# A change to a kernel

A Trainium2 kernel in Tile for eight cores. Each change is traced through the code before it is run; then its result is given, and at the end why.

## The reference

~~~python
import math
import jax, jax.numpy as jnp
from jax import lax
import numpy as np
D_MODEL = 1024
BATCH = 1
SEQ = 256
DEPTH = 2
N_MIXERS = 2
N_CONV_LAYERS = (DEPTH + N_MIXERS - 1) // N_MIXERS
N_ATTN_LAYERS = DEPTH // N_MIXERS
CONV_WIDTH = 3
N_HEADS = 16
N_KV_HEADS = 4
HEAD_DIM = D_MODEL // N_HEADS
GROUP = N_HEADS // N_KV_HEADS
WINDOW = 128
BLOCK = 128
NEG_INF = -1e30
N_BUCKETS = 32
MAX_DISTANCE = 128
PEER_HEADS = 8
N_KEYS = 128
N_EXPERTS = N_KEYS * N_KEYS
PEER_TOPK = 16
QUERY_DIM = 256
SUB_DIM = QUERY_DIM // 2
PEER_CHUNK = 128
RMS_EPS = 1e-6
kernel_name = "hybrid_conv_swa_peer_encoder"
def _rmsnorm(x, g):
    xf = x.astype(jnp.float32)
    y = xf * lax.rsqrt(jnp.mean(xf * xf, axis=-1, keepdims=True) + RMS_EPS)
    return (y * g.astype(jnp.float32)).astype(x.dtype)
def _short_conv_mixer(x, w_in, w_conv, w_out):
    gate_b, gate_c, h = jnp.split(x @ w_in, 3, axis=-1)
    y = lax.conv_general_dilated(
        gate_c * h, w_conv[:, None, :].astype(h.dtype),
        window_strides=(1,), padding=((CONV_WIDTH // 2, CONV_WIDTH // 2),),
        dimension_numbers=("NWC", "WIO", "NWC"), feature_group_count=D_MODEL)
    return (gate_b * y) @ w_out
def _t5_bucket(rel):
    half = N_BUCKETS // 2
    max_exact = half // 2
    ret = jnp.where(rel > 0, half, 0)
    n = jnp.abs(rel)
    nf = jnp.maximum(n, 1).astype(jnp.float32)
    large = max_exact + (jnp.log(nf / max_exact) / math.log(MAX_DISTANCE / max_exact)
                         * (half - max_exact)).astype(jnp.int32)
    large = jnp.minimum(large, half - 1)
    return ret + jnp.where(n < max_exact, n, large)
def _windowed_gqa(x, w_qkv, sink, w_o, rel_bias):
    bsz, s, _ = x.shape
    nb = s // BLOCK
    qkv = x @ w_qkv
    q = qkv[..., :N_HEADS * HEAD_DIM].reshape(bsz, nb, BLOCK, N_KV_HEADS, GROUP, HEAD_DIM)
    k = qkv[..., N_HEADS * HEAD_DIM:(N_HEADS + N_KV_HEADS) * HEAD_DIM].reshape(bsz, s, N_KV_HEADS, HEAD_DIM)
    v = qkv[..., (N_HEADS + N_KV_HEADS) * HEAD_DIM:].reshape(bsz, s, N_KV_HEADS, HEAD_DIM)
    def band(t):
        tp = jnp.pad(t, ((0, 0), (BLOCK, BLOCK), (0, 0), (0, 0)))
        tb = tp.reshape(bsz, nb + 2, BLOCK, N_KV_HEADS, HEAD_DIM)
        return jnp.concatenate([tb[:, :-2], tb[:, 1:-1], tb[:, 2:]], axis=2)
    kw, vw = band(k), band(v)
    scores = jnp.einsum("bnqhgd,bnkhd->bnhgqk", q, kw).astype(jnp.float32) / math.sqrt(HEAD_DIM)
    qi = jnp.arange(BLOCK)[:, None]
    kj = jnp.arange(3 * BLOCK)[None, :]
    rel = kj - BLOCK - qi
    bias = rel_bias[_t5_bucket(rel)].astype(jnp.float32)
    bias = jnp.transpose(bias, (2, 0, 1)).reshape(N_KV_HEADS, GROUP, BLOCK, 3 * BLOCK)
    kpos = jnp.arange(nb)[:, None] * BLOCK - BLOCK + jnp.arange(3 * BLOCK)[None, :]
    valid = (jnp.abs(rel) <= WINDOW)[None] & ((kpos >= 0) & (kpos < s))[:, None, :]
    logits = jnp.where(valid[None, :, None, None], scores + bias, NEG_INF)
    sink_logit = jnp.broadcast_to(sink.astype(jnp.float32).reshape(N_KV_HEADS, GROUP, 1, 1),
                                  logits.shape[:-1] + (1,))
    probs = jax.nn.softmax(jnp.concatenate([logits, sink_logit], axis=-1), axis=-1)[..., :-1]
    out = jnp.einsum("bnhgqk,bnkhd->bnqhgd", probs.astype(vw.dtype), vw)
    return out.reshape(bsz, s, N_HEADS * HEAD_DIM) @ w_o
def _peer(xn, w_q, subkeys, u_tab, v_tab):
    bsz, s, d = xn.shape
    t = xn.reshape(-1, d)
    n_tok = t.shape[0]
    q = (t @ w_q).reshape(n_tok, PEER_HEADS, 2, SUB_DIM)
    sc = jnp.einsum("thpd,hpnd->thpn", q, subkeys).astype(jnp.float32)
    sv, si = lax.top_k(sc, PEER_TOPK)
    cand = (sv[:, :, 0, :, None] + sv[:, :, 1, None, :]).reshape(n_tok, PEER_HEADS, PEER_TOPK * PEER_TOPK)
    cidx = (si[:, :, 0, :, None] * N_KEYS + si[:, :, 1, None, :]).reshape(n_tok, PEER_HEADS, PEER_TOPK * PEER_TOPK)
    top_v, pos = lax.top_k(cand, PEER_TOPK)
    idx = jnp.take_along_axis(cidx, pos, axis=-1)
    g = jax.nn.softmax(top_v, axis=-1)
    n_chunks = n_tok // PEER_CHUNK
    n_sel = PEER_HEADS * PEER_TOPK
    def expert_block(args):
        xc, ic, gc = args
        u = jnp.take(u_tab, ic, axis=0)
        h = jnp.einsum("cd,ced->ce", xc, u)
        a = gc.astype(xc.dtype) * jax.nn.gelu(h, approximate=False)
        return jnp.einsum("ce,ced->cd", a, jnp.take(v_tab, ic, axis=0))
    out = lax.map(expert_block, (t.reshape(n_chunks, PEER_CHUNK, d),
                                 idx.reshape(n_chunks, PEER_CHUNK, n_sel),
                                 g.reshape(n_chunks, PEER_CHUNK, n_sel)))
    return out.reshape(bsz, s, d)
def setup_float32(seed: int = 0) -> dict:
    key = jax.random.key(0)
    ks = jax.random.split(key, 20)
    D = D_MODEL
    nrm = lambda k, shape, scale: jax.random.normal(k, shape, jnp.float32) * scale
    qkv_cols = (N_HEADS + 2 * N_KV_HEADS) * HEAD_DIM
    return {
        "x": nrm(ks[0], (BATCH, SEQ, D), 1.0),
        "conv_norm_g": 1.0 + nrm(ks[1], (N_CONV_LAYERS, D), 0.02),
        "conv_w_in": nrm(ks[2], (N_CONV_LAYERS, D, 3 * D), D ** -0.5),
        "conv_w": nrm(ks[3], (N_CONV_LAYERS, CONV_WIDTH, D), CONV_WIDTH ** -0.5),
        "conv_w_out": nrm(ks[4], (N_CONV_LAYERS, D, D), D ** -0.5),
        "attn_norm_g": 1.0 + nrm(ks[5], (N_ATTN_LAYERS, D), 0.02),
        "attn_w_qkv": nrm(ks[6], (N_ATTN_LAYERS, D, qkv_cols), D ** -0.5),
        "attn_sink": nrm(ks[7], (N_ATTN_LAYERS, N_HEADS), 0.5),
        "attn_w_o": nrm(ks[8], (N_ATTN_LAYERS, N_HEADS * HEAD_DIM, D), (N_HEADS * HEAD_DIM) ** -0.5),
        "rel_bias": nrm(ks[9], (N_BUCKETS, N_HEADS), 0.1),
        "ffn_norm_g": 1.0 + nrm(ks[10], (DEPTH, D), 0.02),
        "peer_w_q": nrm(ks[11], (DEPTH, D, PEER_HEADS * QUERY_DIM), D ** -0.5),
        "peer_subkeys": nrm(ks[12], (DEPTH, PEER_HEADS, 2, N_KEYS, SUB_DIM), SUB_DIM ** -0.5),
        "peer_u": nrm(ks[13], (DEPTH, N_EXPERTS, D), D ** -0.5),
        "peer_v": nrm(ks[14], (DEPTH, N_EXPERTS, D), D ** -0.5),
        "final_norm_g": 1.0 + nrm(ks[15], (D,), 0.02),
    }
def reference_float32(x, conv_norm_g, conv_w_in, conv_w, conv_w_out, attn_norm_g, attn_w_qkv,
              attn_sink, attn_w_o, rel_bias, ffn_norm_g, peer_w_q, peer_subkeys,
              peer_u, peer_v, final_norm_g):
    for i in range(DEPTH):
        j = i // N_MIXERS
        if i % N_MIXERS == 0:
            x = x + _short_conv_mixer(_rmsnorm(x, conv_norm_g[j]), conv_w_in[j], conv_w[j], conv_w_out[j])
        else:
            x = x + _windowed_gqa(_rmsnorm(x, attn_norm_g[j]), attn_w_qkv[j], attn_sink[j],
                                  attn_w_o[j], rel_bias)
        x = x + _peer(_rmsnorm(x, ffn_norm_g[i]), peer_w_q[i], peer_subkeys[i], peer_u[i], peer_v[i])
    return _rmsnorm(x, final_norm_g)
_drawn_inputs = setup_float32
def setup_float32(seed=0):
    import zlib
    import numpy as np
    out = dict(_drawn_inputs(seed))
    spreads = {}
    factors = {'attn_norm_g': 8.0,
     'attn_sink': 8.0,
     'rel_bias': 7.997,
     'ffn_norm_g': 8.0,
     'peer_w_q': 3.693,
     'peer_subkeys': 3.701,
     'peer_u': 4.061,
     'peer_v': 3.651,
     'final_norm_g': 2.877}
    for name, (base, spread) in spreads.items():
        noise = np.random.default_rng([zlib.crc32(name.encode()), seed]).standard_normal(out[name].shape)
        drawn = base * np.exp(spread * noise) if base else spread * noise
        out[name] = __import__('jax').numpy.asarray(drawn.astype(out[name].dtype))
    for name, factor in factors.items():
        out[name] = (out[name] * factor).astype(out[name].dtype)
    return out
def setup_inputs():
    return {k: jnp.asarray(v).astype(jnp.bfloat16) for k, v in setup_float32(0).items()}
def reference(**inputs):
    out = reference_float32(**{k: v.astype(jnp.float32) for k, v in inputs.items()})
    return jax.tree.map(lambda v: v.astype(jnp.bfloat16), out)
~~~

## The kernel

This version passes the check below. Parts that the changes do not touch are left out, as marked.

~~~python
import numpy as np
import ml_dtypes
import concourse.bass as bass
from concourse import mybir
from concourse.kernels.custom_comms import mesh
F32 = mybir.dt.float32
F16 = mybir.dt.float16
BF = mybir.dt.bfloat16
U32 = mybir.dt.uint32
I32 = mybir.dt.int32
A = mybir.AluOpType
AF = mybir.ActivationFunctionType
AX = mybir.AxisListType.X
RG = [list(range(8))]
# ... lines 15 to 22 stand in the diff
def input_shard_spec():
    return {
        "conv_w": (None, None, EIGHT),
        "rel_bias": (None, EIGHT),
        "attn_sink": (None, EIGHT),
        "peer_u": (None, EIGHT, None),
        "peer_v": (None, EIGHT, None),
    }
def bias_onehot():
    t = np.zeros((33, 512), np.float32)
    for u in range(511):
        rel = u - 255
        n = abs(rel)
        if n > 128:
            t[32, u] = -8e30
            continue
        b = max(k for k in range(16) if BUCKET_STARTS[k] <= n)
        t[b + (16 if rel > 0 else 0), u] = 8.0
    return t.astype(ml_dtypes.bfloat16)
def kernel(tc, ins, outs):
    nc = tc.nc
    V, S, P, T = nc.vector, nc.scalar, nc.gpsimd, nc.tensor
    out = outs[0]
    import contextlib
    stack = contextlib.ExitStack()
    with stack:
        cp = stack.enter_context(tc.sbuf_pool(name="const", bufs=1))
        wp = stack.enter_context(tc.sbuf_pool(name="wts", bufs=1))
        ap_ = stack.enter_context(tc.sbuf_pool(name="act", bufs=1))
        sp = stack.enter_context(tc.sbuf_pool(name="small", bufs=1))
        ps = stack.enter_context(tc.psum_pool(name="psum", bufs=2))
        dp = stack.enter_context(tc.tile_pool(name="dram", bufs=1, space=bass.MemoryType.DRAM))
# ... lines 55 to 58 left out
        def order(inst, prev):
            if prev is not None:
                tc.add_manual_dep(inst.ins, prev.ins.name, order_dep, reason="stream order")
            return inst
        def bulk(dst, src, depth=DEPTH):
            d = nc.sync.dma_start(out=dst, in_=src)
            if len(chain) >= depth:
                tc.add_manual_dep(d.ins, chain[-depth].ins.name, sync_dep, reason="bulk load pacing")
            chain.append(d)
        xnat = ap_.tile([128, 2, 1024], BF, name="xnat", tag="gsnd")
        for a in range(2):
            nc.sync.dma_start(out=xnat[:, a, :], in_=ins["x"][0, 128 * a : 128 * a + 128, :])
        grow = cp.tile([43, 128], BF, name="grow")
        gconv = cp.tile([11, 128], BF, name="gconv")
        warm = cp.tile([128, 2], F32, name="warm")
        V.memset(warm[:], 0.0)
        S.activation(warm[:, 1:2], warm[:, 0:1], AF.Gelu)
        nc.scalar.dma_start(out=gconv[0:8, :], in_=ins["conv_norm_g"][0, :].rearrange("(a p) -> a p", p=128))
        nc.scalar.dma_start(out=gconv[8:11, :], in_=ins["conv_w"][0, :, :])
        w_in = wp.tile([128, 8, 3, 128], BF, name="w_in", tag="w_a")
# ... lines 79 to 83 left out
        xown = ap_.tile([32, 1024], BF, name="xown", tag="xa")
        nc.sync.dma_start(out=xown[:], in_=ins["x"][0, bass.ds(pid * 32, 32), :])
# ... lines 86 to 88 left out
        rbx = cp.tile([33, 2], BF, name="rbx")
        V.memset(rbx[:], 1.0)
        nc.sync.dma_start(out=rbx[0:32, :], in_=ins["rel_bias"][:, :])
        ohb = sp.tile([33, 512], BF, name="ohb", tag="scs")
        nc.sync.dma_start(out=ohb[:], in_=nc.inline_tensor(bias_onehot(), name="bias_onehot")[:, :])
        snk = cp.tile([128, 2], BF, name="snk")
        nc.sync.dma_start(out=snk[:], in_=ins["attn_sink"][:, :].to_broadcast([128, 2]))
        io_i = cp.tile([128, 128], I32, name="io_i")
        P.iota(io_i[:], pattern=[[1, 128]], base=0, channel_multiplier=0)
        io_p = cp.tile([128, 1], I32, name="io_p")
        P.iota(io_p[:], pattern=[[0, 1]], base=0, channel_multiplier=1)
# ... lines 100 to 103 left out
        idf = cp.tile([128, 128], F32, name="idf")
        V.tensor_scalar(idf[:], io_f[:], io_pf[:, 0:1], None, A.is_equal)
        io_r = cp.tile([128, 1], F32, name="io_r")
        V.tensor_scalar(io_r[:], io_pf[:], -1.0, 127.0, A.mult, A.add)
        idr = cp.tile([128, 128], BF, name="idr")
        V.tensor_scalar(idr[:], io_f[:], io_r[:, 0:1], None, A.is_equal)
        idb = cp.tile([128, 128], BF, name="idb")
        V.tensor_copy(idb[:], idf[:])
        idh = cp.tile([128, 128], F16, name="idh")
        V.tensor_copy(idh[:], idf[:])
        wz = sp.tile([128, 256], BF, name="wz", tag="sq")
        V.memset(wz[:], 0.0)
        wz_ps = ps.tile([128, 256], F32, name="wz_ps", tag="acc", bufs=4)
        for _ in range(14):
            T.matmul(wz_ps[:], wz[:, 0:128], wz[:], start=True, stop=True)
        ones = cp.tile([128, 128], F32, name="ones")
        V.memset(ones[:], LAM / 1024)
        epst = cp.tile([128, 32], F32, name="epst")
        V.memset(epst[:], 8 * EPS)
        iorep = cp.tile([128, 128, 8], F16, name="iorep")
        io16 = cp.tile([128, 16, 32], F16, name="io16")
        P.tensor_copy(io16[:], io_f[:, 0:16].unsqueeze(2).to_broadcast([128, 16, 32]))
        P.tensor_copy(iorep[:], io_f[:, :].unsqueeze(2).to_broadcast([128, 128, 8]))
        cand = cp.tile([128, 2, 136], F32, name="cand")
        P.memset(cand[:], NEG)
        gall = cp.tile([128, 48], F32, name="gall")
        gps = ps.tile([128, 48], BF, name="gps", tag="mm")
        T.transpose(gps[:, 0:11], gconv[:, :], idb[0:11, 0:11])
# ... lines 132 to 151 stand in the diff
                last = op()
            return last
        xh = ap_.tile([128, 2, 8, 256], F16, name="xh", tag="ah")
        ss = cp.tile([128, 2], F32, name="ss")
        junk = sp.tile([128, 2, 1024], BF, name="junk", tag="eq")
        for a in range(2):
            act_last = S.activation(junk[:, a], xnat[:, a, :], AF.Square, accum_out=ss[:, a : a + 1])
        msA = cp.tile([128, 2], F32, name="msA")
        rsA = cp.tile([128, 2], F32, name="rsA")
        steps = [lambda: V.tensor_scalar(msA[:], ss[:], LAM / 1024, LAM * EPS, A.mult, A.add)] + newton_ops(rsA[:], msA[:], 2)
        phA = ap_.tile([128, 1794], F32, name="phA", tag="grcv")
        RB, cv, gb, yv, RB2, zc = (phA[:, 256 * j : 256 * j + 256] for j in range(6))
        zp = phA[:, 1536:1794]
        gp = {g: ps.tile([128, 256], F32, name=f"gp{g}", tag="acc", bufs=4) for g in (1, 2, 0)}
        pe_last = None
        def conv_mm(k, gs):
            last = pe_last
            for g in gs:
                for hl in range(2):
# ... lines 171 to 178 stand in the diff
                for a in range(2):
                    pe_last = order(T.transpose(tp[:, kk, a * 128 : a * 128 + 128], xnat[:, a, k * 128 : k * 128 + 128], idb[:]), pe_last)
            for kk in range(2):
                k = 2 * j + kk
                if j == 0:
                    dve_last = order(V.tensor_scalar(xh[:, 0, k, :], tp[:, kk, :], g_conv[:, k : k + 1], None, A.mult), dve_last)
                else:
                    act_last = order(S.activation(xh[:, 0, k, :], tp[:, kk, :], AF.Copy, scale=g_conv[:, k : k + 1]), act_last)
            for kk in range(2):
                k = 2 * j + kk
# ... lines 189 to 200 stand in the diff
            if k == 0:
                for a in range(2):
                    m = T.matmul(rb_ps[:, a * 128 : a * 128 + 128], rsA[:, a : a + 1].to_broadcast([128, 128]), idf[:], start=True, stop=True)
                    pe_last = order(m, pe_last)
                V.tensor_copy(RB, rb_ps[:])
                V.tensor_tensor(RB2, RB, RB, A.mult)
                V.memset(zp[:, 0:1], 0.0)
                V.memset(zp[:, 257:258], 0.0)
            pe_last = conv_mm(k, (0,))
# ... lines 210 to 228 stand in the diff
        order(V.tensor_copy(snf[:], snk[:].unsqueeze(2).to_broadcast([128, 2, 2])), dve_last)
        nsnf = cp.tile([128, 2, 2], F32, name="nsnf")
        order(V.tensor_scalar(nsnf[:], snf[:], -1.0, None, A.mult), dve_last)
        def a2a_tok(snd):
            rcv = ap_.tile([128, 8, 64], F16, name="sp_rcv")
# ... lines 234 to 250 stand in the diff
                self.rows = rows
# ... lines 252 to 273 stand in the diff
            def rb(self):
                return self.rstd[:].unsqueeze(1).to_broadcast([128, 8, self.w])
        def split_x(nm, xs, npass):
            h0, nh = nm.t0 // 16, nm.w // 16
            vw = lambda a: a.rearrange("p k (h t) -> p h k t", t=16)
            rb = nm.rstd[:].rearrange("p (h t) -> p h t", t=16).unsqueeze(2).to_broadcast([128, nh, 8, 16])
            xg = vw(nm.xg[:])
            hs = slice(h0, h0 + nh)
            V.tensor_tensor(xs[:, hs, 0], xg, rb, A.mult)
            if npass == 2:
                xn = sp.tile([128, nh, 8, 16], F32, name="xn", tag="xn")
                V.tensor_tensor(xn[:], xg, rb, A.mult)
                return V.tensor_tensor(xs[:, hs, 1], xn[:], xs[:, hs, 0], A.subtract)
        def new_xs(npass):
            return ap_.tile([128, 2, npass, 8, 16], F16, name=f"xs{npass}")
        def new_xa(npass):
            return ap_.tile([128, 2, 8, npass, 8, 16], F16, name="xa", tag="xa")
        def gather_all(xs, npass):
            xr = ap_.tile([128, 8, 2, npass, 8, 16], F16, name="xa", tag="xa")
            mesh.tile_mesh_allgather_device(
                tc, xr[:].rearrange("p r a h k t -> p r (a h k t)"), xs[:].rearrange("p a h k t -> p (a h k t)"), "R p f -> S p R f", replica_groups=RG
            )
            return xr[:].rearrange("p r a h k t -> p a r h k t")
        def gather_x(xs, xa, hf):
            mesh.tile_mesh_allgather_device(
                tc, xa[:, hf].rearrange("p r h k t -> p r (h k t)"), xs[:, hf].rearrange("p h k t -> p (h k t)"), "R p f -> S p R f", replica_groups=RG
            )
        rcv = a2a_tok(snd)
        w_o = wp.tile([128, 8, 1024], BF, name="w_o0", tag="w_o")
        for k in range(8):
            bulk(w_o[:, k, :], ins["conv_w_out"][0, k * 128 : k * 128 + 128, :])
        def load_sk(l):
            skn = wp.tile([128, 2, 8, 128], BF, name="skn", tag="skT")
# ... lines 307 to 310 left out
        def load_wq(l):
            wq = wp.tile([128, 8, 2048], BF, name="wq", tag="wq")
# ... lines 313 to 316 left out
        def prep_sk(skn, prev=None):
            skT = skn[:].rearrange("p a b d -> p (a b) d")
            for a in range(2):
                tp = ps.tile([128, 8, 128], BF, name="tps", tag="tr")
                for b in range(8):
                    order(T.transpose(tp[:, b, :], skn[:, a, b, :], idb[:]), prev)
                S.copy(
                    skT[:, a * 8 : a * 8 + 8, :].rearrange("p m (a b) -> p m a b", b=8),
                    tp[:].rearrange("p b (m a) -> p m a b", m=8),
                )
            return skT
        def new_u():
            return [wp.tile([128, 8, 8, 128], BF, name=f"uT{j}", tag=f"uT{j}") for j in range(2)]
# ... lines 330 to 332 left out
        def prep_u(uT, i0, i1, engines, prev=None):
            last = prev
            for i in range(i0, i1):
                blk = uT[i // 8][:, i % 8]
                tp = ps.tile([128, 8, 128], BF, name="tpu", tag="tr")
                for k in range(8):
                    m = T.transpose(tp[:, k, :], blk[:, k, :], idb[:])
                    if k == 0:
                        order(m, last)
                last = m
                if engines[i % len(engines)] == "a":
                    S.copy(blk, tp[:])
                else:
                    V.tensor_copy(blk, tp[:])
            return last
        def load_v(l, after=None):
            vt = wp.tile([128, 16, 1024], BF, name="vt", tag="vt")
# ... lines 350 to 354 left out
        def peer(xt, xs, xa, l, wts, ublocks, early, gamma_next, done):
            skn, wq, uT, vt = wts
            npass = 2 if l == 0 else 1
            ge = ap_.tile([128, 16, 2, 128], F32 if npass == 2 else F16, name="ge", tag="ge")
            def expert_h(i2):
                prep_u(uT, max(2 * i2, ublocks), 2 * i2 + 2, "a")
                hp = ps.tile([128, 2, 256], F32, name="hp", tag="acc", bufs=4)
                for ii in range(2):
                    i = 2 * i2 + ii
                    for k in range(8):
                        for hl in range(npass):
                            mm = T.matmul(
# ... lines 367 to 371 left out
            for i2 in range(early):
                h_last, _ = expert_h(i2)
            skT = prep_sk(skn, h_last) if l == 0 else skn
            W = 32 * npass
            qp = [ps.tile([128, 8, W], F32, name=f"qp{b}", tag="mm") for b in range(2)]
# ... lines 377 to 425 left out
            po = sp.tile([128, 2, 16], U32, name="pos")
            ra = lambda a0, a1, b0, b1: sv[:, :, 0, a0:a1].unsqueeze(3).to_broadcast([128, 2, a1 - a0, b1 - b0])
            rb_ = lambda a0, a1, b0, b1: sv[:, :, 1, b0:b1].unsqueeze(2).to_broadcast([128, 2, a1 - a0, b1 - b0])
            c8 = cand[:].rearrange("p h (a b) -> p h a b", b=8)
            V.tensor_tensor(c8[:, :, 0:8, :], ra(0, 8, 0, 8), rb_(0, 8, 0, 8), A.add)
            V.tensor_tensor(c8[:, :, 8:16, 0:1], ra(8, 16, 0, 1), rb_(8, 16, 0, 1), A.add)
            V.tensor_tensor(c8[:, :, 16:17, :], ra(0, 1, 8, 16), rb_(0, 1, 8, 16), A.add)
            for hh in range(2):
                cf = cand[:, hh]
                c2 = sp.tile([128, 136], F32, name="c2", tag="xn")
# ... lines 436 to 438 left out
                V.max_index(po[:, hh, 0:8], tv[:, hh, 0:8], cf)
                V.max_index(po[:, hh, 8:16], tv[:, hh, 8:16], c2[:])
            sel = sp.tile([128, 3, 32], F16, name="sel")
            te = sp.tile([128, 2, 16], F32, name="te")
            V.tensor_tensor(te[:], tv[:], tv[:, :, 0:1].to_broadcast([128, 2, 16]), A.subtract)
            ee = sp.tile([128, 2, 16], F32, name="ee")
            S.activation(te[:], te[:], AF.Tanh, scale=0.5)
            V.tensor_scalar(ee[:], te[:], -1.0, 1.0, A.mult, A.add)
            V.reciprocal(ee[:], ee[:])
            V.scalar_tensor_tensor(ee[:], te[:], 1.0, ee[:], A.add, A.mult)
            pa = sp.tile([128, 2, 32], U32, name="pa")
            pv = po[:].rearrange("p a b -> p (a b)")
            V.tensor_scalar(pa[:, 0, :], pv, 3, 15, A.logical_shift_right, A.bitwise_and)
            V.tensor_scalar(pa[:, 1, :], pv, 4, 8, A.logical_shift_right, A.bitwise_and)
            V.scalar_tensor_tensor(pa[:, 1, :], pv, 7, pa[:, 1, :], A.bitwise_and, A.bitwise_or)
            paf = sp.tile([128, 2, 32], F16, name="paf")
            V.tensor_copy(paf[:], pa[:])
            eq = sp.tile([128, 2, 16, 32], F16, name="eq")
            V.tensor_tensor(
                eq[:], paf[:].unsqueeze(2).to_broadcast([128, 2, 16, 32]),
                io16[:].unsqueeze(1).to_broadcast([128, 2, 16, 32]), A.is_equal,
            )
            V.tensor_tensor(eq[:], eq[:], sir[:].rearrange("p q a h k -> p q a (h k)"), A.mult)
            for w in (8, 4, 2):
                V.tensor_tensor(eq[:, :, 0:w], eq[:, :, 0:w], eq[:, :, w : 2 * w], A.add)
            V.tensor_tensor(sel[:, 0:2, :], eq[:, :, 0], eq[:, :, 1], A.add)
            zs = sp.tile([128, 2], F32, name="zs")
            V.tensor_reduce(zs[:], ee[:], AX, A.add)
            rz = sp.tile([128, 2], F32, name="rz")
            V.reciprocal(rz[:], zs[:])
            V.tensor_tensor(sel[:, 2, :].rearrange("p (h k) -> p h k", h=2), ee[:], rz[:].unsqueeze(2).to_broadcast([128, 2, 16]), A.mult)
            selh = sp.tile([128, 3, 32], F16, name="selh")
            V.transpose(selh[:].rearrange("p a b -> p (a b)"), sel[:].rearrange("p a b -> p (a b)"))
            oh = ap_.tile([128, 2, 2, 128, 8], F16, name="oh", tag="ah")
            gsnd = ap_.tile([128, 2, 128, 16], F16, name="gsnd", tag="gsnd")
            grcv = ap_.tile([128, 2, 8, 256], F16, name="grcv", tag="grcv")
            for c in range(4):
                t0, t1 = c * 8, c * 8 + 8
                bc = lambda q: selh[:, q, t0:t1].unsqueeze(1).to_broadcast([128, 128, 8])
                ohi, ohj = oh[:, c % 2, 0], oh[:, c % 2, 1]
                V.tensor_tensor(ohi, iorep[:], bc(0), A.is_equal)
                V.tensor_tensor(ohj, iorep[:], bc(1), A.is_equal)
                V.tensor_tensor(ohi, ohi, bc(2), A.mult)
                for c2_ in range(2):
                    gps_ = ps.tile([128, 4, 128], F32, name="gps_", tag="mm")
                    for tt in range(4):
                        t = 4 * c2_ + tt
                        T.matmul(gps_[:, tt, :], ohj[:, :, t], ohi[:, :, t], start=True, stop=True)
                    tb0 = (t0 + 4 * c2_) % 16
                    S.copy(gsnd[:, c // 2, :, tb0 : tb0 + 4], gps_[:].rearrange("p t i -> p i t"))
                if c % 2 == 1:
                    hf = c // 2
                    mesh.tile_mesh_alltoall_device(
                        tc, grcv[:, hf], gsnd[:, hf].rearrange("p (s i) t -> p s (i t)", s=8), replica_groups=RG
                    )
            for i2 in range(early, 8):
                _, last_gelu = expert_h(i2)
            if l == 0:
                order(S.activation(warm[:, 1:2], warm[:, 0:1], AF.Exp), last_gelu)
            ah = ap_.tile([128, 2, 16, 128], F16, name="ah", tag="ah")
            odt = F32 if npass == 2 else F16
            osn = ap_.tile([128, 2, 2, 512], odt, name="osn", tag="ge")
            orc = ap_.tile([128, 2, 2, 9, 64], odt, name="orc", tag="gsnd")
# ... lines 502 to 508 stand in the diff
                    vw = lambda a: a.rearrange("p i (r t) -> p i r t", t=16)
                    gv = grcv[:, hf].rearrange("p r (i t) -> p i r t", t=16)[:, isl]
                    V.tensor_tensor(vw(ah[:, hf, isl]), vw(ge[:, isl, hf]), gv, A.mult)
            last = None
# ... lines 513 to 532 stand in the diff
                    if hf == 1 and j == 1:
                        last = done(-1, nm0, last)
                    tsl = slice(16 * hf, 16 * hf + 16)
                    V.tensor_reduce(xo[:, g0:g1, tsl], orc[:, hf, j].rearrange("p r (k t) -> p k t r", t=16), AX, A.add)
                    m = nm.feed(j, g0, g1, last if hf == 1 and j == 1 else None)
                nm0, sm0 = nm, m
            return xo, done(1, nm, m)
        uT = new_u()
        load_u(uT, 0, 0, 6)
        wq = load_wq(0)
        skn = load_sk(0)
# ... lines 544 to 550 stand in the diff
        pe_last = nm.feed(1, 4, 8)
        xs_last = split_x(nm, xs, 2)
        xa = gather_all(xs, 2)
        pe_last = prep_u(uT, 4, 6, "a", pe_last)
        tb_ps = ps.tile([2, 512], F32, name="tb_ps", tag="mm")
        order(T.matmul(tb_ps[:], rbx[:], ohb[:], start=True, stop=True), pe_last)
        tb = sp.tile([2, 512], BF, name="tb", tag="eq")
        order(V.tensor_copy(tb[:], tb_ps[:]), xs_last)
        tbd = dp.tile([2, 512], BF, name="tbd")
        nc.sync.dma_start(out=tbd[:, :], in_=tb[:])
        bt = cp.tile([128, 2, 2, 256], BF, name="bt")
        for q in range(2):
            base = tbd[:, :]
            src = bass.AP(base.tensor, base.offset + 128 - 128 * q, [[1, 128], [512, 2], [1, 256]])
            nc.sync.dma_start(out=bt[:, :, q, :], in_=src)
        xs_a = new_xs(2)
        xa_a = [None]
        def after0(hf, nm, last):
            if hf < 0:
                gather_x(xs_a, xa_a[0], 0)
                return prep_u(uT1, 0, 4, "a", last)
            if hf == 0:
                xa_a[0] = new_xa(2)
            split_x(nm, xs_a, 2)
            if hf == 1:
                gather_x(xs_a, xa_a[0], 1)
            return last
        w_a = wp.tile([128, 8, 320], BF, name="w_a", tag="w_a")
# ... lines 579 to 587 left out
        w_o1 = wp.tile([128, 8, 1024], BF, name="w_o1", tag="w_o")
        for k in range(8):
            bulk(w_o1[:, k, :], ins["attn_w_o"][0, k * 128 : k * 128 + 128, :])
        skn1 = load_sk(1)
        wq1 = load_wq(1)
        uT1 = new_u()
        load_u(uT1, 1, 0, 16)
        x2, pe_last = peer(x1, xs, xa, 0, (skn, wq, uT, vt), 6, 3, g_attn, after0)
        xa = xa_a[0]
        qk_ps = ps.tile([128, 2, 256], F32, name="qk_ps", tag="mm")
        vT_ps = ps.tile([64, 256], F32, name="vT_ps", tag="mm")
        qT = ap_.tile([128, 256], F32, name="qT")
        kT = ap_.tile([128, 256], F32, name="kT")
        vT = ap_.tile([64, 256], F16, name="vT")
        nat = lambda a, hf: a.rearrange("p (r h t) -> p h r t", h=2, t=16)[:, hf]
        rt = lambda a: a.rearrange("p (r t) -> p r t", t=16)
        def project(hf, dst, c0, c1, prev=None):
            for k in range(8):
                for hl in range(2):
                    m = T.matmul(dst, w_a[:, k, c0:c1], xa[:, hf, :, hl, k, :], start=(k == 0 and hl == 0), stop=(k == 7 and hl == 1))
                    if k == 0 and hl == 0:
                        order(m, prev)
            return m
        cs = [slice(128 * hf, 128 * hf + 128) for hf in range(2)]
        pe_last = project(0, qk_ps[:, 0, cs[0]], 0, 128, pe_last)
        S.copy(nat(qT[:], 0), rt(qk_ps[:, 0, cs[0]]))
        pe_last = project(0, qk_ps[:, 1, cs[0]], 128, 256, pe_last)
        V.tensor_copy(nat(kT[:], 0), rt(qk_ps[:, 1, cs[0]]))
        pe_last = project(0, vT_ps[:, cs[0]], 256, 320, pe_last)
        V.tensor_copy(nat(vT[:], 0), rt(vT_ps[:, cs[0]]))
        pe_last = prep_u(uT1, 4, 5, "a", pe_last)
        pe_last = project(1, qk_ps[:, 1, cs[1]], 128, 256, pe_last)
        kt_last = V.tensor_copy(nat(kT[:], 1), rt(qk_ps[:, 1, cs[1]]))
        vt1 = load_v(1, kt_last)
        pe_last = project(1, qk_ps[:, 0, cs[1]], 0, 128, pe_last)
        S.copy(nat(qT[:], 1), rt(qk_ps[:, 0, cs[1]]))
        mx = ap_.tile([128, 2, 2], F32, name="mx")
        nmx = ap_.tile([128, 2, 2], F32, name="nmx")
        rsum = ap_.tile([128, 2, 2], F32, name="rsum")
        pe = ap_.tile([128, 2, 2, 256], F16, name="pe", tag="grcv")
        lg = [ps.tile([128, 2, 256], F32, name=f"lg{h}", tag="acc", bufs=4) for h in range(2)]
        for h in range(2):
            for q in range(2):
                T.matmul(lg[h][:, q, :], qT[64 * h : 64 * h + 64, 128 * q : 128 * q + 128], kT[64 * h : 64 * h + 64, :], start=True, stop=False)
                pe_last = T.matmul(lg[h][:, q, :], idr[:], bt[:, h, q, :], start=False, stop=True)
            V.tensor_reduce(mx[:, h, :], lg[h][:], AX, A.max)
            V.scalar_tensor_tensor(nmx[:, h], mx[:, h], -0.125, nsnf[:, h], A.mult, A.min)
            for q in range(2):
                last_exp = S.activation(pe[:, h, q, :], lg[h][:, q, :], AF.Exp, bias=nmx[:, h, q : q + 1], scale=0.125, accum_out=rsum[:, h, q : q + 1])
        project(1, vT_ps[:, cs[1]], 256, 320, pe_last)
        V.tensor_copy(nat(vT[:], 1), rt(vT_ps[:, cs[1]]))
        v_ps = ps.tile([128, 2, 64], F16, name="v_ps", tag="tr")
        for a in range(2):
            T.transpose(v_ps[:, a, :], vT[:, a * 128 : a * 128 + 128], idh[0:64, 0:64])
        vv = ap_.tile([128, 2, 64], F16, name="vv")
        V.tensor_copy(vv[:], v_ps[:])
        es = ap_.tile([128, 2, 2], F32, name="es")
        V.tensor_tensor(es[:], nmx[:], nsnf[:], A.subtract)
        last_exp = order(S.activation(es[:], es[:], AF.Exp), last_exp)
        V.tensor_tensor(rsum[:], rsum[:], es[:], A.add)
        V.reciprocal(rsum[:], rsum[:])
        o_ps = ps.tile([128, 2, 2, 64], F32, name="o_ps", tag="mm")
        for h in range(2):
            pT_ps = ps.tile([128, 2, 256], F16, name="pT_ps", tag="tr")
            for q in range(2):
                for kt in range(2):
                    T.transpose(pT_ps[:, kt, 128 * q : 128 * q + 128], pe[:, h, q, 128 * kt : 128 * kt + 128], idh[:])
            pT = sp.tile([128, 2, 256], F16, name="pT", tag=("xg", "sq")[h])
            if h == 0:
                order(S.activation(warm[:, 1:2], warm[:, 0:1], AF.Gelu), S.copy(pT[:], pT_ps[:]))
            else:
                V.tensor_copy(pT[:], pT_ps[:])
            for q in range(2):
                for kt in range(2):
                    T.matmul(o_ps[:, q, h, :], pT[:, kt, 128 * q : 128 * q + 128], vv[:, kt, :], start=(kt == 0), stop=(kt == 1))
        on = sp.tile([128, 2, 2, 64], F32, name="on", tag="xn")
        os_ = sp.tile([128, 2, 2, 128], F16, name="os_", tag="eq")
        rq = rsum[:].rearrange("p h q -> p q h").unsqueeze(3).to_broadcast([128, 2, 2, 64])
        V.tensor_tensor(os_[:, 0].rearrange("p q (h d) -> p q h d", h=2), o_ps[:], rq, A.mult)
        V.tensor_tensor(on[:], o_ps[:], rq, A.mult)
        V.tensor_tensor(os_[:, 1], on[:].rearrange("p q h d -> p q (h d)"), os_[:, 0], A.subtract)
        oT_ps = ps.tile([128, 2, 256], F16, name="oT_ps", tag="tr")
        for hl in range(2):
            for q in range(2):
                pe_last = T.transpose(oT_ps[:, hl, 128 * q : 128 * q + 128], os_[:, hl, q, :], idh[:])
        snd = ap_.tile([128, 8, 2, 32], F16, name="sp_snd")
        V.tensor_copy(snd[:], oT_ps[:].rearrange("p l (s t) -> p s l t", t=32))
# ... lines 675 to 681 stand in the diff
        pe_last = nm.feed(1, 4, 8)
        split_x(nm, xs1, 1)
        xa1 = gather_all(xs1, 1)
        prep_u(uT1, 8, 10, "a", pe_last)
        yo_t = []
        def after1(hf, nm, last):
            if hf == 0:
# ... lines 689 to 717 stand in the diff
~~~

## The check

Each version is built for the chip and then run in the instruction-level simulator with its race detector on. The run must end, and the outputs must be finite and agree with the reference within bounds. A version can fail by a data race, a semaphore race, a deadlock, NaN or inf, wrong values, a read of memory that it has not written, or a refusal by the build. The simulator fills memory that was never written with NaN and refuses most reads of bytes that still belong to an earlier tile. Tile gives a tile its slot at its first write; tiles of one tag take their slots in the order in which the code first writes them, while other ready work may be reordered; a deadlock over slots is found when the kernel is built.

## Change 1, to the kernel above

~~~diff
--- before.py
+++ after.py
@@ -15,8 +15,7 @@
 EIGHT = ("core_a", "core_b", "hbm")
 EPS = 1e-6
 NEG = -3.0e38
-NC = 0.703952253
-LAM = 4.0 / NC**6
+LAM = 5.017462593721899
 DEPTH = 4
 GROUPS_P = ((0, 4), (4, 8))
 BUCKET_STARTS = [0, 1, 2, 3, 4, 5, 6, 7, 8, 12, 16, 23, 32, 46, 64, 91]
@@ -132,20 +131,16 @@
         dve_last = V.tensor_copy(gall[:, 32:43], gps[:, 0:11])
         g_conv, g_ffn, g_attn, g_fin, cw = gall[:, 32:40], (gall[:, 0:8], gall[:, 8:16]), gall[:, 16:24], gall[:, 24:32], gall[:, 40:43]
         def newton_ops(dst, m, n, np_=128):
-            ii = sp.tile([np_, n], I32, name="nw_i", tag=f"nwi{n}")
             y = sp.tile([np_, n], I32, name="nw_y", tag=f"nwy{n}")
             yf = y[:].bitcast(F32)
+            r = sp.tile([np_, n], F32, name="nw_r", tag=f"nwr{n}")
             t = sp.tile([np_, n], F32, name="nw_t", tag=f"nwt{n}")
-            y1 = sp.tile([np_, n], F32, name="nw_y1", tag=f"nwy1{n}")
             return [
-                lambda: V.tensor_scalar(ii[:].bitcast(U32), m.bitcast(U32), 1, None, A.logical_shift_right),
-                lambda: V.tensor_scalar(y[:], ii[:], -1.0, float(0x5F1FFFF9), A.mult, A.add),
+                lambda: V.tensor_scalar(y[:], m.bitcast(I32), -0.5, 1596981248.0, A.mult, A.add),
                 lambda: V.tensor_tensor(t[:], yf, yf, A.mult),
-                lambda: V.tensor_tensor(t[:], t[:], m, A.mult),
-                lambda: V.scalar_tensor_tensor(y1[:], t[:], 2.38924456, yf, A.subtract, A.mult),
-                lambda: V.tensor_tensor(t[:], y1[:], y1[:], A.mult),
-                lambda: V.tensor_tensor(t[:], t[:], m, A.mult),
-                lambda: V.scalar_tensor_tensor(dst, t[:], 3.0 / (NC * NC), y1[:], A.subtract, A.mult),
+                lambda: V.tensor_tensor(r[:], t[:], m, A.mult),
+                lambda: V.scalar_tensor_tensor(t[:], r[:], -3.1110730406498495, r[:], A.add, A.mult),
+                lambda: V.scalar_tensor_tensor(dst, t[:], 4.351145299669926, yf, A.add, A.mult),
             ]
         def newton(*a):
             for op in newton_ops(*a):
@@ -171,8 +166,8 @@
                     last = order(T.matmul(gp[g][:], w_in[:, k, g, :], xh[:, hl, k, :], start=(k == 0 and hl == 0), stop=(k == 7 and hl == 1)), last)
             return last
         tps = []
-        for j, tag in enumerate(("tr", "tr", "mm", "tr")):
-            tp = ps.tile([128, 2, 256], BF, name="tp", tag=tag)
+        for j, tag in enumerate(("tr", "tr", "mm", "acc")):
+            tp = ps.tile([128, 2, 256], BF, name="tp", tag=tag, bufs=4 if tag == "acc" else 2)
             tps.append(tp)
             for kk in range(2):
                 k = 2 * j + kk
@@ -189,12 +184,9 @@
                 dve_last = order(V.scalar_tensor_tensor(xh[:, 1, k, :], tp[:, kk, :], g_conv[:, k : k + 1], xh[:, 0, k, :], A.mult, A.subtract), dve_last)
                 if steps:
                     dve_last = order(steps.pop(0)(), dve_last)
-            if j == 2:
-                for k in range(4):
-                    pe_last = conv_mm(k, (1, 2))
         while steps:
             dve_last = order(steps.pop(0)(), dve_last)
-        for k in range(4, 8):
+        for k in range(8):
             pe_last = conv_mm(k, (1, 2))
         rb_ps = ps.tile([128, 256], F32, name="rb_ps", tag="mm")
         for k in range(8):
@@ -210,19 +202,14 @@
         V.tensor_tensor(zc, gp[1][:], RB2, A.mult)
         V.tensor_tensor(zp[:, 1:257], gp[2][:], zc, A.mult)
         V.tensor_scalar(cv, zp[:, 1:257], cw[:, 1:2], None, A.mult)
-        V.tensor_tensor(gb, gp[0][:], RB, A.mult)
         V.scalar_tensor_tensor(cv, zp[:, 0:256], cw[:, 0:1], cv, A.mult, A.add)
         V.scalar_tensor_tensor(cv, zp[:, 2:258], cw[:, 2:3], cv, A.mult, A.add)
-        V.tensor_tensor(yv, gb, cv, A.mult)
+        V.tensor_tensor(cv, cv, RB, A.mult)
+        V.tensor_tensor(yv, gp[0][:], cv, A.mult)
         snd = ap_.tile([128, 8, 2, 32], F16, name="sp_snd")
         yvv = yv.rearrange("p (s t) -> p s t", t=32)
         V.tensor_copy(snd[:, :, 0, :], yvv)
         dve_last = V.tensor_tensor(snd[:, :, 1, :], yvv, snd[:, :, 0, :], A.subtract)
-        x0T = ap_.tile([128, 8, 32], F32, name="x0T", tag="xr", bufs=2)
-        xo_ps = ps.tile([128, 8, 32], BF, name="xo_ps", tag="mm")
-        for k in range(8):
-            order(T.transpose(xo_ps[:, k, :], xown[:, k * 128 : k * 128 + 128], idb[0:32, 0:32]), pe_last)
-        order(V.tensor_copy(x0T[:], xo_ps[:]), dve_last)
         order(T.transpose(gps[:, 16:48], grow[0:32, :], idb[0:32, 0:32]), pe_last)
         order(V.tensor_copy(gall[:, 0:32], gps[:, 16:48]), dve_last)
         snf = cp.tile([128, 2, 2], F32, name="snf")
@@ -234,17 +221,19 @@
             mesh.tile_mesh_alltoall_device(tc, rcv[:], snd[:].rearrange("p s h t -> p s (h t)"), replica_groups=RG)
             return rcv
         def proj_out(rcv, w, resid, name, prev):
-            xt = ap_.tile([128, 8, 32], F32, name=name, tag="xr", bufs=2)
-            for g0, g1 in GROUPS_P:
-                po = ps.tile([128, 4, 64], F32, name="po", tag="mm")
+            xt = ap_.tile([128, 8, 32], F32, name=name, tag="xr")
+            po = [ps.tile([128, 4, 64], F32, name="po", tag="mm") for _ in GROUPS_P]
+            for db in range(8):
+                prev = order(T.matmul(po[db // 4][:, db % 4, :], *resid(db), start=(db % 4 == 0), stop=False), prev)
+            for j, (g0, g1) in enumerate(GROUPS_P):
                 for db in range(g0, g1):
                     for r in range(8):
-                        m = T.matmul(po[:, db - g0, :], w[:, r, db * 128 : db * 128 + 128], rcv[:, r, :], start=(r == 0), stop=(r == 7))
+                        m = T.matmul(po[j][:, db - g0, :], w[:, r, db * 128 : db * 128 + 128], rcv[:, r, :], start=False, stop=(r == 7 and db == g1 - 1))
                         if g0 == 0 and db == 0 and r == 0:
                             order(m, prev)
-                n = g1 - g0
-                V.tensor_tensor(xt[:, g0:g1, :], po[:, 0:n, 0:32], resid[:, g0:g1, :], A.add)
-                V.tensor_tensor(xt[:, g0:g1, :], po[:, 0:n, 32:64], xt[:, g0:g1, :], A.add)
+                lo = sp.tile([128, 4, 32], F32, name="po_lo", tag="xn")
+                S.copy(lo[:], po[j][:, :, 32:64])
+                V.tensor_tensor(xt[:, g0:g1, 0:32], po[j][:, :, 0:32], lo[:], A.add)
             return xt, m
         class Norm:
             def __init__(self, xt, gamma, t0, w, eng=None, rows=False):
@@ -252,22 +241,29 @@
                 self.eng = eng or V
                 self.xt, self.gamma, self.t0, self.w = xt, gamma, t0, w
                 self.sm = ps.tile([128, 32], F32, name="sm_ps", tag="mm")
+                self.out = self.sm[0:32, 0:1] if rows else self.sm[:, 0:w]
                 self.xg = sp.tile([128, 8, w], F32, name="xg", tag="xg")
-                self.sq = sp.tile([128, 8, w], F32, name="sq", tag="sq")
-                self.red = sp.tile([128, 2, w], F32, name="red", tag="red")
-                self.add_stat(epst[:, 0:w], True, False)
+                self.sq = sp.tile([128, 8, 2 * w if rows else w], F32, name="sq", tag="sq")
+                T.matmul(self.out, *((epst[:, 0:32], ones[:, 0:1]) if rows else (ones[:], epst[:, 0:w])), start=True, stop=False)
                 self.rstd = sp.tile([128, w], F32, name="rstd", tag="rstd")
-            def add_stat(self, v, start, stop):
+            def add_stat(self, v, stop):
                 if self.rows:
-                    return T.matmul(self.sm[0 : self.w, 0:1], v, ones[:, 0:1], start=start, stop=stop)
-                return T.matmul(self.sm[:, 0 : self.w], ones[:], v, start=start, stop=stop)
+                    return T.matmul(self.out, v, ones[:, 0:1], start=False, stop=stop)
+                return T.matmul(self.out, ones[:], v, start=False, stop=stop)
             def feed(self, j, g0, g1, prev=None):
                 x = self.xt[:, g0:g1, self.t0 : self.t0 + self.w]
                 w = self.w
-                V.tensor_tensor(self.sq[:, g0:g1], x, x, A.mult)
-                V.tensor_reduce(self.red[:, j, :], self.sq[:, g0:g1].rearrange("p k t -> p t k"), AX, A.add)
-                m = order(self.add_stat(self.red[:, j, :], False, j == 1), prev)
-                self.eng.tensor_tensor(self.xg[:, g0:g1], x, self.gamma[:, g0:g1].unsqueeze(2).to_broadcast([128, g1 - g0, w]), A.mult)
+                xg = self.xg[:, g0:g1]
+                if self.rows:
+                    xx = x.unsqueeze(2).to_broadcast([128, g1 - g0, 2, w])
+                    V.tensor_tensor(self.sq[:, g0:g1].rearrange("p k (a t) -> p k a t", a=2), xx, xx, A.mult)
+                    xg = self.xg[:].rearrange("p (k j) t -> p k j t", j=2)[:, :, j]
+                else:
+                    V.tensor_tensor(self.sq[:, g0:g1], x, x, A.mult)
+                m = prev
+                for db in range(g0, g1):
+                    m = order(self.add_stat(self.sq[:, db], db == 7), m)
+                self.xg_last = self.eng.tensor_tensor(xg, x, self.gamma[:, g0:g1].unsqueeze(2).to_broadcast([128, g1 - g0, w]), A.mult)
                 if j == 1 and not self.rows:
                     newton(self.rstd[:], self.sm[:, 0:w], w)
                 return m
@@ -502,7 +498,9 @@
             for hf in range(2):
                 for j, (g0, g1) in enumerate(GROUPS_P):
                     P.tensor_copy(orc[:, hf, j, 8].rearrange("p (k t) -> p k t", t=16), xt[:, g0:g1, 16 * hf : 16 * hf + 16])
-            xo = ap_.tile([128, 8, 32], F32, name=f"xpeer{l}", tag="xr", bufs=2)
+            xo = ap_.tile([128, 8, 64], F32, name=f"xpeer{l}", tag="xp")
+            if l == 0:
+                P.memset(xo[:, :, 32:64], 0.0)
             for hf in range(2):
                 for i4 in range(4):
                     isl = slice(4 * i4, 4 * i4 + 4)
@@ -513,20 +511,20 @@
             for hf in range(2):
                 nm = Norm(xo, gamma_next, 16 * hf, 16, rows=(l == 1))
                 for j, (g0, g1) in enumerate(GROUPS_P):
-                    vp = ps.tile([128, 4, 128], F32, name="vp", tag="acc", bufs=4)
-                    for db in range(g0, g1):
-                        for i in range(16):
-                            last = mm = T.matmul(vp[:, db - g0, :], vt[:, i, db * 128 : db * 128 + 128], ah[:, hf, i, :], start=(i == 0), stop=(i == 15))
-                            if hf == 1 and db == 4 and i == 0:
-                                order(mm, sm0)
                     piece = osn[:, hf, j].rearrange("p (s k t) -> p s k t", s=8, t=16)
                     rpiece = orc[:, hf, j, 0:8]
-                    src = vp[:].rearrange("p k (s t) -> p s k t", t=16)
-                    if hf == 1 and j == 1:
-                        S.copy(piece[:, 0:4], src[:, 0:4])
-                        V.tensor_copy(piece[:, 4:8], src[:, 4:8])
-                    else:
-                        S.copy(piece, src)
+                    for a0, a1 in ((g0, g1 - 1), (g1 - 1, g1)) if hf == 1 and j == 1 else ((g0, g1),):
+                        vp = ps.tile([128, a1 - a0, 128], F32, name="vp", tag="acc", bufs=4)
+                        for db in range(a0, a1):
+                            for i in range(16):
+                                last = mm = T.matmul(vp[:, db - a0, :], vt[:, i, db * 128 : db * 128 + 128], ah[:, hf, i, :], start=(i == 0), stop=(i == 15))
+                                if hf == 1 and db == 4 and i == 0:
+                                    order(mm, sm0)
+                        src = vp[:].rearrange("p k (s t) -> p s k t", t=16)
+                        if a1 - a0 == 1:
+                            order(V.tensor_copy(piece[:, :, a0 - g0 : a1 - g0], src), nm.xg_last)
+                        else:
+                            S.copy(piece[:, :, a0 - g0 : a1 - g0], src)
                     mesh.tile_mesh_alltoall_device(tc, rpiece, piece.rearrange("p s k t -> p s (k t)"), replica_groups=RG)
                     if hf == 1 and j == 0:
                         done(0, nm0, None)
@@ -544,7 +542,7 @@
         load_u(uT, 0, 6, 16)
         pe_last = prep_u(uT, 0, 4, "a", pe_last)
         vt = load_v(0)
-        x1, pe_last = proj_out(rcv, w_o, x0T, "x1", pe_last)
+        x1, pe_last = proj_out(rcv, w_o, lambda db: (xown[:, db * 128 : db * 128 + 128], idb[0:32, 0:64]), "x1", pe_last)
         xs = new_xs(2)
         nm = Norm(x1, g_ffn[0], 0, 32, P)
         nm.feed(0, 0, 4)
@@ -675,7 +673,7 @@
         rcv = a2a_tok(snd)
         skT1 = prep_sk(skn1)
         pe_last = prep_u(uT1, 5, 8, "av", pe_last)
-        x3, pe_last = proj_out(rcv, w_o1, x2, "x3", pe_last)
+        x3, pe_last = proj_out(rcv, w_o1, lambda db: (idf[:], x2[:, db, :]), "x3", pe_last)
         xs1 = new_xs(1)
         nm = Norm(x3, g_ffn[1], 0, 32, P)
         nm.feed(0, 0, 4)
@@ -689,29 +687,32 @@
                 return last
             if hf < 0:
                 hf = 0
-            rs = sp.tile([16, 1], F32, name="rs")
-            newton(rs[:], nm.sm[0:16, 0:1], 1, 16)
+            rs = sp.tile([32, 1], F32, name="rs")
+            newton(rs[:], nm.sm[0:32, 0:1], 1, 32)
             if hf == 0:
-                yo_t.append(ap_.tile([16, 2, 1024], BF, name="yo", tag="grcv"))
+                yo_t.append(ap_.tile([32, 2, 512], BF, name="yo", tag="grcv"))
             yo = yo_t[0][:, hf]
-            for j in range(2):
-                yo_ps = ps.tile([16, 512], F32, name="yo_ps", tag="tr")
-                for k in range(4):
-                    last = order(T.transpose(yo_ps[:, k * 128 : k * 128 + 128], nm.xg[:, 4 * j + k], idf[:]), last)
-                dst = yo[:, 512 * j : 512 * j + 512]
-                if j == 0:
+            xgv = nm.xg[:].rearrange("p (k j) t -> p k (j t)", j=2)
+            for b in range(2):
+                yo_ps = ps.tile([32, 256], F32, name="yo_ps", tag="tr")
+                for kk in range(2):
+                    last = order(T.transpose(yo_ps[:, kk * 128 : kk * 128 + 128], xgv[:, 2 * b + kk], idf[:]), last)
+                dst = yo[:, 256 * b : 256 * b + 256]
+                if b == 0 or hf == 0:
                     S.activation(dst, yo_ps[:], AF.Copy, scale=rs[:, 0:1])
                 else:
                     V.tensor_scalar(dst, yo_ps[:], rs[:, 0:1], None, A.mult)
             if hf == 1:
-                ya = wp.tile([16, 8, 1024], BF, name="ya0", tag="uT0")
-                yc = wp.tile([16, 8, 1024], BF, name="ya1", tag="uT1")
+                ya = wp.tile([32, 8, 512], BF, name="ya0", tag="uT0")
+                yc = wp.tile([32, 8, 512], BF, name="ya1", tag="uT1")
                 with tc.collective(replica_groups=RG, shared_outs=[ya[:], yc[:]], sems=1) as cc:
                     (recv,) = cc.sems
                     n = cc.remote_dma_broadcast_einops(ya[:], yo_t[0][:, 0], remote_sem=recv, repeat="R p f -> S p R f")
                     n += cc.remote_dma_broadcast_einops(yc[:], yo_t[0][:, 1], remote_sem=recv, repeat="R p f -> S p R f")
                     cc.wait_inc(recv, n, acquire=[ya[:], yc[:]])
+                ov = out[0, :, :].rearrange("(r h t) (j d) -> h j t r d", h=2, t=16, j=2)
                 for h, y in ((0, ya), (1, yc)):
-                    nc.sync.dma_start(out=out[0, :, :].rearrange("(r h t) d -> h t r d", h=2, t=16)[h], in_=y[:])
+                    for j in range(2):
+                        (nc.sync if j == 0 else nc.scalar).dma_start(out=ov[h, j], in_=y[16 * j : 16 * j + 16])
             return last
         peer(x3, xs1, xa1, 1, (skT1, wq1, uT1, vt1), 10, 0, g_fin, after1)
~~~

### Trace

1. The hunks, in order.
 - `LAM` becomes 5.01746. `newton_ops` drops `ii` and `y1`, adds `r` (tag `nwr{n}`), and has six ops in place of eight.
 - The fourth `tp` moves from PSUM tag `tr` to `acc`, and `conv_mm(k, (1, 2))` moves wholly after the loop.
 - `gb` goes; `cv` is scaled by `RB`, and `yv` reads `gp[0]` in PSUM. `x0T` and `xo_ps` go.
 - `proj_out` opens two `mm` banks, adds the residual by matmul, and copies the low half to `po_lo` (tag `xn`). Tag `xr` drops to one slot.
 - `Norm` reduces `sq` on TensorE. Its rows mode uses 32 rows and an interleaved `xg`.
 - `xo` becomes [128,8,64] with tag `xp`. The last `vp` is split 3+1, its second copy ordered after `nm.xg_last`.
 - `after1` works on 32 partitions and stores with four DMAs.

2. Does the new reciprocal root give the right value? With input m = 1, bits 1065353216, y has bits 1596981248 − 532676608 = 1064304640, so y = 0.9375 and r = 0.8789. At m = 1.58, y = 0.7917 and r = 0.992; at m = 2, r = 0.945; at m = 3.5, r = 0.875. So r stays in about [0.875, 0.992].
 The result times √m is √r·(r² − 3.11107r + 4.35115): 2.23993 at 0.875, 2.24001 at 0.9, 2.23993 at 0.96 and 2.24001 at 0.992. √LAM = 2.23997. The error is about 2e-5, and it is one factor per token, so it cannot reorder a top-k. The constant 1596981248 is a multiple of 128 and thus exact in fp32. Each op takes at most one PSUM input (`m`). `t` is rewritten from `r` only. No value fault arises here.

3. `steps` now holds 7 ops. The kk loops pop up to 8 under `if steps`, and `while steps` takes the rest, so `rsA` is written before the `rb_ps` matmuls.

4. Can the `acc` slots lock? First writes in code order are `wz_ps`, `tp` (j=3), `gp1`, `gp2`, `gp0`. That is five tiles on four slots. `wz_ps` is finished after 14 matmuls that wait for nothing later, so `gp0` gets its slot. `tp` j=2 shares `mm` with the live `gps`; `rb_ps` takes `tp`'s slot after its readers, none of which waits for `rb_ps`. The tags total 2+2+4 = 8 banks, and a `tp` is 1 KiB.

5. Convolution algebra: `zc = gp1·RB²`, `zp = gp2·zc`, then taps, then `cv·RB`, then `gp[0]·cv`. That equals the old `gb·cv`. `V.tensor_tensor(yv, gp[0][:], cv, A.mult)` has one PSUM operand.

6. `proj_out`, layer 0. The residual operands are `xown[:, db*128…]` [32,128] and `idb[0:32, 0:64]` [32,64]. The output is [128,64]: columns 0–31 are x transposed and 32–63 are zero, since identity columns past 31 have no one in rows 0–31.
 Layer 1: `idf` times `x2[:, db, :]` [128,64], both fp32. Who writes columns 32–63 of `x2`? `P.memset(xo[:, :, 32:64], 0.0)` under `l == 0` does, for all eight blocks.

7. Is the accumulation sound with one `start`? For db = 0, `start=(db % 4 == 0)` clears the bits of the whole bank and writes its columns. db 1, 2 and 3 find clear bits and overwrite; db = 4 does the same in the second bank. The Trainium skill's PSUM page names exactly this idiom: the first matmul in the bank clears, later groups on disjoint columns overwrite.
 It needs db 0 first, and `prev = order(…, prev)` chains all eight. The r-matmuls touch the same columns as their residual, so they follow it; the db = 0, r = 0 one is also ordered after the chain. `stop` falls only on db = 3 and db = 7 at r = 7; the page says that flag has no observable effect. One bank thus has one start and one stop.

8. Evacuation: `S.copy(lo[:], po[j][:, :, 32:64])`, then VectorE reads columns 0–31 together with `lo`. Both touch one bank, but VectorE consumes `lo`, so it waits for ScalarE. `lo` is 512 B in the `xn` slot. The second copy waits for the first add, which waits only for the first copy. There is no cycle.

9. `xr` with one slot: `x1` is last read by the `orc` copies in the first peer, and `x3` is written much later. `xp`: `xpeer1` is first written after the residual matmuls read `x2`. `xown` shares tag `xa` with `gather_all`, whose tile comes after `proj_out`; the slot waits for the residual matmuls. Space grows by 1 KiB for `xp`/`xr`, less `red` and the Newton scratch. The total cannot be formed.

10. `Norm` without rows: the seed contributes 128·(LAM/1024)·8·EPS = LAM·EPS. Then `ones` times `sq[:, db]` for db 0–7 accumulates, stopping at db = 7. With rows, `sq` is [128,8,32] with the 16 squares twice; the output is `sm[0:32, 0:1]`, so rows 16–31 repeat rows 0–15. `xg` block 4j+k goes to index 2k+j.

11. `after1`: `xgv[:, k]` holds columns (j t), so its transpose puts features j·512 + k·128 + p on partition 16j+t. `dst` for b takes k = 2b and 2b+1, which covers 512 columns. `ov[h, j]` is [16,8,512], and `y[16*j : 16*j + 16]` matches. All 32 partitions of `rs` are written by the Newton on `sm[0:32]`.

12. The split `vp`: for hf = 1, j = 1 the ranges are (4,7) and (7,8). The copies fill `piece[:, :, 0:3]` and `[:, :, 3:4]`. They lie in two banks, so ScalarE and VectorE do not meet. The trigger `db == 4` is still in the first range. There are five `vp` tiles on four slots, each freed by a copy.

13. Can `order(V.tensor_copy(…), nm.xg_last)` lock? `nm.feed(0, …)` for hf = 1 ran in the j = 0 trip, so the attribute exists, on VectorE. In layer 1 that write to the one-slot tag `xg` must wait for the transposes of `nm0.xg`, which stand later, in `done(-1, nm0, last)`.
 Those transposes are ordered after `last`, the final `vp` matmul. They need `nm0.xg`, `idf` and a `tr` slot. None needs the ordered `tensor_copy` or its all-to-all, and `vp` matmuls need `acc` slots freed by earlier copies. So the chain is matmuls, transposes, `xg` write, `tensor_copy`, all-to-all, `feed(1)`. It is open at its start.
 In layer 0 `xg` is released by `split_x` inside `done(0, nm0, None)`, written before it.

14. `sq` has one slot too, now released by TensorE stat matmuls. For hf = 1 the write waits for `nm0`'s matmuls, which wait for the earlier exchanges only. That is free of a loop.

15. The final stores split each half between `nc.sync` and `nc.scalar`, to disjoint output elements, after `cc.wait_inc` acquires `ya` and `yc`.

16. Weighing. No fault was found. The riskiest new access is the residual accumulated in a bank with a single `start`, closed by the ordered chain `prev = order(T.matmul(po[db // 4]…))`. Next is the order edge after `nm.xg_last`, closed by `done(-1, …)` needing neither the ordered `tensor_copy` nor its all-to-all. The forecast is a pass, with slight doubt left for slot scheduling and left-out lines.

Verdict before the run: it passes the check (chance of passing: 85 in 100).

### Result

The version gave wrong values.

~~~text
AssertionError: relative error 2.386680e-02 > 2e-2
assert 0.023866795436746118 < 0.02
~~~

## Trying a fix

The message gives a relative error of 0.023867 against 2e-2. It names no tensor, so a loss of accuracy is inferred. The six-op `newton_ops` evaluates one quadratic: √r·(r² − 3.11107r + 4.35115) swings between 2.23993 and 2.24001 around √LAM = 2.23997, about 2e-5, where the removed second Newton step left below 1e-6. Step 2's common-factor argument fails: in the convolution the root scales a branch added to the unscaled residual, three factors in all, and each attention key has its own error. With `ffn_norm_g` and `attn_norm_g` raised by 8 and the query and subkey weights by 3.7, large logits likely amplify this through softmax and top-k. A repair must restore the root's accuracy; refining inside `newton_ops` covers every `Norm`, `rsA` and `rs`.

~~~diff
--- before.py
+++ after.py
@@ -141,5 +141,9 @@
                 lambda: V.tensor_tensor(r[:], t[:], m, A.mult),
                 lambda: V.scalar_tensor_tensor(t[:], r[:], -3.1110730406498495, r[:], A.add, A.mult),
-                lambda: V.scalar_tensor_tensor(dst, t[:], 4.351145299669926, yf, A.add, A.mult),
+                lambda: V.scalar_tensor_tensor(r[:], t[:], 4.351145299669926, yf, A.add, A.mult),
+                lambda: V.tensor_tensor(t[:], r[:], r[:], A.mult),
+                lambda: V.tensor_tensor(t[:], t[:], m, A.mult),
+                lambda: V.tensor_scalar(t[:], t[:], -0.5 / LAM, 1.5, A.mult, A.add),
+                lambda: V.tensor_tensor(dst, t[:], r[:], A.mult),
             ]
         def newton(*a):
~~~

With y1 near √LAM/√m, the added step y1·(1.5 − 0.5·m·y1²/LAM) squares the 2e-5 error, leaving fp32 rounding. No tile is added, and each op has at most one PSUM input. `steps` grows to 11 ops; eight can be popped and `while steps` drains the others before `rb_ps`. The remaining risk is that the error comes from another numeric change, such as the fp32 residual matmul, or that the original margin was already thin. Chance of passing: 77 in 100.

The patched version passed the check.

The run confirms that a more accurate root brings the error under the bound; it does not show by which path the error grew, and it was not made on a chip. The patch cures the fault. It gives up all of the shortening of `newton_ops`, which now returns nine ops where the code before change 1 returned eight; the rest of change 1 stays. Two counts in the try are wrong: `newton_ops` returned five ops, not "six-op", so `steps` grows from 6 to 10, not "11 ops". No other place needs mending.

## Why change 1 failed

A shortened root must keep an error that everything downstream can bear. How far the error can be enlarged depends on scales in the printed code: norm gain 8 gives q and k entries a spread near 8, so q·k·0.125 has a spread near 64 and PEER subkey scores near 109. Before the change, two corrections (`2.38924456`, then `3.0 / (NC * NC)`) left a relative error below 1e-6 apart from rounding, and that version passed. That the error grows along this chain is inferred, since no run isolates its stages. A chip would compute the same less accurate root: the Trainium skill's VectorE page gives fp32 arithmetic, and the coefficients set the error.

The trace in hindsight. Step 2 went wrong. Its error figure recounts correctly: "The error is about 2e-5". It then closed with "it is one factor per token, so it cannot reorder a top-k" and "No value fault arises here." That holds only for the order of one token's own scores under exact scaling; even there the softmax weights change, since they depend on score differences that the factor scales. The three-tap `cv`, the keys of other tokens under `AF.Exp` and the unscaled residual all combine different errors.

The error was also never compared with that of the removed code. With the old seed r lies in about [0.75, 0.844], where the first correction leaves at most about 6.5e-4. The second is a Newton step that leaves about 1.5 times the square of that, some 6e-7. One correction was dropped for an error tens of times larger.

Steps 1 and 3 also miscount, without consequence: the new `newton_ops` returns five ops, not six, so `steps` holds 6, not 7, and `rsA` is still written before the `rb_ps` matmuls. In step 2, y at m = 1.58 is 0.7925, not 0.7917; its r of 0.992 is right.

The patched version keeps every line that steps 4 to 15 examine, residual matmuls included, and passes.

To carry over. When a change shortens a reciprocal-root iteration, compute the worst relative error of both fits and carry it through the logit scales and the places where tokens mix; a per-token factor keeps the order of that token's own scores, but it still changes a softmax or a gelu, and it no longer cancels once tokens or an unscaled residual are combined.
